# A change to a kernel

A Trainium2 kernel in raw Bass. Each change is traced through the code before it is run; then its result is given, and at the end why.

## The inputs

From the reference program:

~~~python
D_MODEL = 1024
BATCH = 1
SEQ = 512
DEPTH = 2
GRID_W = 64
Q_BLOCK = 128
N_BRANCHES = 4
BRANCH_WIDTH = 256
A_Q_HEADS = 4
A_KV_HEADS = 2
A_HEAD_DIM = 64
ROPE_THETA = 10000.0
SSM_HEADS = 4
SSM_HEAD_DIM = 64
SSM_GROUPS = 2
SSM_STATE = 128
SSM_CONV = 5
SSM_CHUNK = 128
DIFF_HEADS = 4
DIFF_QK_DIM = 32
DIFF_V_DIM = 64
REL_BUCKETS = 32
REL_MAX_DIST = 128
SGU_GROUPS = 4
SGU_GROUP_DIM = 64
SGU_CHUNK = 128
N_EXPERTS = 16
EC_CAPACITY = 2
D_FF_EXPERT = 1024
PLE_DIM = 256
EPS = 1e-6
IN_SIZES = (
    A_Q_HEADS * A_HEAD_DIM, A_KV_HEADS * A_HEAD_DIM, A_KV_HEADS * A_HEAD_DIM,
    SSM_HEADS * SSM_HEAD_DIM, SSM_HEADS * SSM_HEAD_DIM,
    SSM_GROUPS * SSM_STATE, SSM_GROUPS * SSM_STATE, SSM_HEADS, SSM_HEADS,
    DIFF_HEADS * 2 * DIFF_QK_DIM, DIFF_HEADS * 2 * DIFF_QK_DIM, DIFF_HEADS * DIFF_V_DIM,
    2 * SGU_GROUPS * SGU_GROUP_DIM,
)
IN_WIDTH = sum(IN_SIZES)
CONV_CH = SSM_HEADS * SSM_HEAD_DIM + 2 * SSM_GROUPS * SSM_STATE
N_MIXERS = 2
def setup_inputs(seed=0):
    out = dict(first_inputs(seed))
    for name, value in second_inputs(seed + 1).items():
        if name != "x":
            out[name + "_2"] = value
    return out
def setup_inputs(seed=0):
    import zlib
    import numpy as np
    out = dict(_drawn_inputs(seed))
    spreads = {}
    factors = {'g_qnorm': 6.839, 'g_knorm': 6.635, 'd_skip': 2.954, 'g_ple': 3.607, 'ffn_conv_b_2': 2.77}
    for name, (base, spread) in spreads.items():
        noise = np.random.default_rng([zlib.crc32(name.encode()), seed]).standard_normal(out[name].shape)
        drawn = base * np.exp(spread * noise) if base else spread * noise
        out[name] = __import__('jax').numpy.asarray(drawn.astype(out[name].dtype))
    for name, factor in factors.items():
        out[name] = (out[name] * factor).astype(out[name].dtype)
    return out
~~~

## The kernel

This version passes the check below. Parts that the changes do not touch are left out, as marked.

~~~python
import math
from contextlib import ExitStack, contextmanager
import concourse.bass as bass
import numpy as np
from concourse import mybir
F32 = mybir.dt.float32
F32R = mybir.dt.float32r
ALU = mybir.AluOpType
ACT = mybir.ActivationFunctionType
AXX = mybir.AxisListType.X
P = 128
S = 512
# ... lines 13 to 47 left out
    def ge(self, n):
        return self.sem, self.base + n
# ... lines 50 to 80 left out
class Tile:
    def __init__(self, srcs, groups, needs=None, pre_act=None, pre_dve=None, late_rest=False):
        self.srcs, self.groups, self.needs, self.pre_act, self.pre_dve = srcs, groups, needs, pre_act, pre_dve
        self.late_rest = late_rest
        self.elems = elements(srcs)
class Group:
    def __init__(self, steps, n, act=None, dve=None):
        self.steps, self.n, self.act, self.dve, self.needs, self.step_needs = steps, n, act, dve, None, {}
class Ring:
    def __init__(self, v, ctx, size, raw_slots, at=None):
        nc, sig = v.nc, v.sig
        def sb(name, i, dt):
            if at is None:
# ... lines 94 to 102 left out
        self.tiles, self.due, self.elems, self.summed = 0, {}, {}, {}
# ... lines 104 to 135 left out
class Dense:
    def __init__(self, v, ctx, tiles, raw_slots=3, banks=None, at=None, ring=None, first_banks=()):
        self.v, self.tiles = v, tiles
# ... lines 139 to 151 left out
        self.bank, self.before, last_in = [], [], {}
        for k in range(len(self.flat)):
            bank = first_banks[k] if k < len(first_banks) else banks[(k - len(first_banks)) % len(banks)]
            self.bank.append(bank)
            self.before.append(last_in.get(id(bank)))
# ... lines 157 to 159 left out
        for g in self.flat:
            a += g.act is not None
            d += g.dve is not None
# ... lines 163 to 177 left out
    def run(self, pool=None, after_load=None, side=None, lead=None, tail=None, following=()):
        v, tiles, first, flat, ring, n0 = self.v, self.tiles, self.first, self.flat, self.ring, self.n0
# ... lines 180 to 182 left out
        raw = lead is not None and lead.raw
# ... lines 184 to 273 left out
        def bank_free(pe, k):
            b = self.before[k]
            if b is None:
                for taken in v.bank_taken.get(id(self.bank[k]), ()):
# ... lines 278 to 382 left out
        def _(pe):
# ... lines 384 to 387 left out
            for n, t in enumerate(() if whole else tiles):
# ... lines 389 to 391 left out
                if t.needs:
                    pe.wait_ge(*t.needs)
# ... lines 394 to 404 left out
                for i, g in enumerate(t.groups):
                    k = first[n] + i
                    bank_free(pe, k)
                    if g.needs:
                        pe.wait_ge(*g.needs)
# ... lines 410 to 428 left out
class Norm:
# ... lines 430 to 492 left out
    def tail_act(self, act, k):
        kt = self.kt_of.get(k)
        if kt is not None and kt < KT - 1:
# ... lines 496 to 524 left out
class RawNorm(Norm):
# ... lines 526 to 547 left out
    def tail_act(self, act, k):
        kt = self.kt_of.get(k)
        if kt is not None and kt < self.in_tail:
            self.square(act, kt)
            self.raw_high(act, kt)
    def tail_dve(self, dve, k):
        kt = self.kt_of.get(k)
        if kt is not None and 1 <= kt <= self.rests_in_tail:
# ... lines 556 to 606 left out
class RawAddedNorm(RawFeatureNorm):
# ... lines 608 to 611 left out
    def tail_dve(self, dve, k):
        super().tail_dve(dve, k)
        kt = self.kt_of.get(k)
        if kt is not None and kt >= 2:
# ... lines 616 to 619 left out
class RouterNorm(Norm):
# ... lines 621 to 656 left out
    def tail_act(self, act, k):
        super().tail_act(act, k)
        if self.kt_of.get(k) == 6:
            act.wait_ge(*self.parts_summed.ge(1))
            act.activation(self.parts[:], self.v.ps[5][:], ACT.Copy).then_inc(*self.parts_copied.inc())
    def tail_pe(self, pe, k):
        kt = self.kt_of.get(k)
# ... lines 664 to 711 left out
class DoubleNorm(Norm):
    def __init__(self, v, turn, gains, sq, dense, groups):
        super().__init__(v, turn, gains, sq, dense, groups)
        self.second_sum, self.x_gained, self.pair_order = v.sig("second_sum"), v.sig("x_gained"), v.sig("double_norm_order")
# ... lines 716 to 721 left out
    def tail_pe(self, pe, k):
        kt = self.kt_of.get(k)
# ... lines 724 to 753 left out
    def gain_x(self, dve, kts):
        v = self.v
        dve.wait_ge(*self.rows.ge(2))
        for kt in kts:
            dve.scalar_tensor_tensor(out=v.x[:, kt, :], in0=v.x[:, kt, :], scalar=v.gains[:, 48 + kt:49 + kt], in1=v.ps[6][:],
                                     op0=ALU.mult, op1=ALU.mult).then_inc(*self.x_gained.inc())
class RawDoubleNorm(RawNorm, DoubleNorm):
    behind, in_tail, rests_in_tail, sums_row, spread_row = 1, 7, 6, 3, 7
    def tail_pe(self, pe, k):
        kt = self.kt_of.get(k)
        if kt is not None and kt >= 2:
# ... lines 765 to 824 left out
def out_tiles(v, w, a_hi, a_lo, kts=KT, needs=None):
    tiles = []
    for c in range(D // 256):
        groups = [Group([((kt * 256 + b * P, P), (a_hi[:, kt, :], a_lo[:, kt, :])) for kt in range(kts)], S, None, add_to_x(v, 2 * c + b)) for b in range(2)]
        tiles.append(Tile([(0, w_rows(w, c * 256, 256, kt=kts))], groups, needs=needs if c == 0 else None))
    return tiles
def k_part_tile(v, w, g, halves, needs):
    groups = [Group([((b * D + kt * P, P), halves[b]) for b in range(2)], S, None, add_to_x(v, kt)) for kt in range(KT)]
    return Tile([(0, w_rows(w, 0, D, k0=g * 256, kt=2))], groups, needs=needs)
# ... lines 834 to 1664 left out
def mixer(v, lead, turn):
# ... lines 1666 to 1696 left out
    tiles = [features(CU, [gelu_to(m.uv[:, b, :]) for b in range(2)]), features(CV, [gelu_to(m.uv[:, 2 + b, :]) for b in range(2)]),
             features(CDQ, [scaled_query(b) for b in range(2)]), features(CDK, [copy_to(m.dk[:, b, :]) for b in range(2)]),
             Tile([(0, w_rows(w_diff_dt, 0, 264))], [tokens_out(v, tb, 264, 264, diff_values_and_step(tb)) for tb in range(TB)]),
             features(CQ, [copy_to(m.q[:, b, :]) for b in range(2)]),
             features(CKV, [copy_to(m.kf[:]), copy_to(m.val[:].rearrange("p b c -> p (b c)"))])]
    tiles += [features(c0, [channel_to(2 * i + b) for b in range(2)]) for i, c0 in enumerate((CX, CB, CC))]
    tiles.append(features(CZ, [(z_tanh(b), z_gate(b)) for b in range(2)]))
# ... lines 1704 to 1719 left out
    for n in (3, 2, 0, 1):
        for blk in range(8):
            gate = features_out(v, 0, P, gate_tanh(i))
            proj = Group([((8 * P + kc * P, P), (m.br_hi[:, 2 * n + kc, :], m.br_lo[:, 2 * n + kc, :])) for kc in range(2)], S, None, merge(i, n, blk))
            proj.needs = branch_done[n] if blk == 0 else None
# ... lines 1725 to 1727 left out
    gate_adds = sum(g.dve is not None for t in tiles for g in t.groups)
    tiles += out_tiles(v, v.io["w_out"][layer, :, :].rearrange("a k n -> (a k) n"), m.m_hi, m.m_lo, needs=None)
# ... lines 1730 to 1757 left out
    if layer.start == 0:
        v.small_values.wire(tiles, 2)
        tiles[1].pre_act = tiles[1].pre_dve = lambda eng: eng.wait_ge(*v.constants_here)
        tiles[1].needs = v.constants_here
    dense = Dense(v, None, tiles, banks=v.ps[0:2], ring=v.ring, first_banks=v.ps[5:7] if lead.raw else ())
    m.dense = dense
    tiles[-4].groups[0].needs = sig("dve_took").ge(gate_adds - 1)
    tiles[-4].groups[0].step_needs[KT - 1] = sig("dve_took").ge(gate_adds)
    for t, n in ((11, 3), (19, 2), (27, 0), (35, 1)):
        tiles[t].groups[1].needs = {3: sig("sgu_lo"), 2: sig("diff_lo"), 0: sig("gqa_taken"), 1: sig("y_lo")}[n].ge(2)
    loads.gates_done, loads.merges_done = sig("group_summed").ge(gate_groups), sig("dve_took").ge(gate_adds)
    after = RouterNorm(v, turn, v.gain("g_moe"), m.gate, m.acc[:, 0, :], dense, range(len(dense.flat) - KT, len(dense.flat)))
    tiles[6].pre_dve = after.gain_router
# ... lines 1771 to 2275 left out
    tiles = []
# ... lines 2277 to 2280 left out
    after = next_norm(sq, dense, range(KT))
# ... lines 2282 to 2285 left out
    dense.run(lead=lead, tail=after, following=following, after_load=loads)
# ... lines 2287 to 2361 left out
        tiles = [{"g": gates, "v": vals, "d": downs}[kind][s] for kind, s in order]
# ... lines 2363 to 2366 left out
        after = next_norm(v.h_plain, dense, range(len(dense.flat) - KT, len(dense.flat)))
        dense.run(lead=lead, tail=after, following=following)
        return after
class ForgettingAttention:
    def __init__(self, v, ctx, dense_done):
# ... lines 2372 to 2385 left out
        (self.scored, self.maxed, self.exped, self.normed, self.probs_turned, self.copied, self.pv_done, self.hi_taken, self.lo_taken,
         self.rows_in, self.rows_masked, self.order) = (
            sig(n) for n in ("scores_ready", "max_ready", "exp_ready", "probs_ready", "probs_turned", "turned_copied", "pv_done",
                             "heads_hi_taken", "heads_lo_taken", "forget_rows_in", "forget_rows_masked", "side_dve_order"))
        self.units = []
        for g in range(4):
            for i in range(8):
                at, far = (9 + 8 * g + i, 1) if g < 3 else (33 + 2 * i, 2)
                self.units.append((g, i // 4, TB - 1 - i % 4, at, far))
    def pe_mid(self, pe, slot):
        pass
    def act_mid(self, act, slot):
        pass
    def at_step(self, slot, far):
        return [u for u, (_, _, _, at, f) in enumerate(self.units) if at + far * f == slot]
    def pe(self, pe, slot):
        for u in self.at_step(slot, 3):
            self.values(pe, u)
        for u in self.at_step(slot, 0):
            self.scores(pe, u)
        for u in self.at_step(slot, 2):
            self.turn(pe, u)
    def act(self, act, slot):
        for u in self.at_step(slot, 3):
            if self.units[u][2] == 0:
                self.take_high(act, u)
        for u in self.at_step(slot, 2):
            self.copies(act, u)
        for u in self.at_step(slot, 0):
            self.exps(act, u)
    def dve(self, dve, slot):
        for u in self.at_step(slot, 1):
            self.normalise(dve, u)
        for u in self.at_step(slot, 3):
            if self.units[u][2] == 0:
                self.take_low(dve, u)
        for u in self.at_step(slot, 0):
            self.maxima(dve, u)
    def scores(self, pe, u):
        g, b, qb, _, _ = self.units[u]
        keys = (qb + 1) * P
        if u % 8 == 0:
            pe.wait_ge(*self.dense_done(3 * g + 2))
        if u >= 1:
            pe.wait_ge(*self.maxed.ge(2 * u))
        for j in range(2):
            r = slice(64 * j, 64 * j + 64)
            pe.matmul(self.s_ps[j][:, 0:keys], self.q[g % 2][r, b, qb * P:(qb + 1) * P], self.k[g % 2][r, b, 0:keys], start=True, stop=True).then_inc(*self.scored.inc())
    def mask_rows(self, pool):
        for u, (g, b, qb, _, _) in enumerate(self.units):
            if u % 8 == 0:
                pool.wait_ge(*self.rows_in.ge(64 * (g + 1)))
            if u >= 1:
                pool.wait_ge(*self.maxed.ge(2 * u))
            rows = self.rows[g % 2][:, 2 * b:2 * b + 2, qb * P:(qb + 1) * P]
            pool.tensor_tensor(rows, rows, self.v.mask[:].unsqueeze(1).to_broadcast([P, 2, P]), ALU.add).then_inc(*self.rows_masked.inc())
    def maxima(self, dve, u):
        g, b, qb, _, _ = self.units[u]
        keys = (qb + 1) * P
        dve.wait_ge(*self.rows_masked.ge(u + 1))
        if u >= 3:
            dve.wait_ge(*self.probs_turned.ge(2 * (u - 2)))
        for j in range(2):
            dve.wait_ge(*self.scored.ge(2 * u + j + 1))
            dve.tensor_tensor_reduce(self.probs[u % 3][j][:, 0:keys], self.s_ps[j][:, 0:keys], self.rows[g % 2][:, 2 * b + j, 0:keys], -1.0, 3.0e38,
                                     ALU.add, ALU.min, self.nmax[u % 3][:, j:j + 1]).then_inc(*self.maxed.inc())
    def exps(self, act, u):
        keys = (self.units[u][2] + 1) * P
        for j in range(2):
            p = self.probs[u % 3][j][:, 0:keys]
            act.wait_ge(*self.maxed.ge(2 * u + j + 1))
            act.activation(p, p, ACT.Exp, bias=self.nmax[u % 3][:, j:j + 1], scale=-1.0, accum_out=self.total[u % 3][:, j:j + 1]).then_inc(*self.exped.inc())
    def normalise(self, dve, u):
        keys = (self.units[u][2] + 1) * P
        r = self.total[u % 3]
        dve.wait_ge(*self.exped.ge(2 * u + 2))
        dve.reciprocal(r[:, 2:4], r[:, 0:2]).then_inc(*self.order.inc())
        dve.wait_ge(*self.order.ge(u + 1))
        for j in range(2):
            p = self.probs[u % 3][j][:, 0:keys]
            dve.tensor_scalar(p, p, r[:, 2 + j:3 + j], None, ALU.mult).then_inc(*self.normed.inc())
# ... lines 2467 to 2472 stand in the diff
                last = pe.transpose(self.t_ps[j][:, kb * P:(kb + 1) * P], self.probs[u % 3][j][:, kb * P:(kb + 1) * P], self.v.ident[:])
            last.then_inc(*self.probs_turned.inc())
    def copies(self, act, u):
        nk = self.units[u][2] + 1
        if u >= 2:
            act.wait_ge(*self.pv_done.ge(u - 1))
        for j in range(2):
            act.wait_ge(*self.probs_turned.ge(2 * u + j + 1))
            act.activation(self.turned[u % 2][j][:, 0:nk, :], self.t_ps[j][:, 0:nk * P].rearrange("p (k q) -> p k q", q=P), ACT.Copy).then_inc(*self.copied.inc())
    def values(self, pe, u):
        g, b, qb, _, _ = self.units[u]
        pe.wait_ge(*self.copied.ge(2 * u + 2))
        if u % 8 == 0:
            pe.wait_ge(*self.dense_done(3 * g + 3))
        if qb == TB - 1 and u >= 4:
            pe.wait_ge(*self.lo_taken.ge(u // 4))
        for kb in range(qb + 1):
            for j in range(2):
                h = 2 * b + j
                last = pe.matmul(self.o_ps[64 * j:64 * j + 64, qb * P:(qb + 1) * P], self.val[g % 2][:, kb, h * 64:(h + 1) * 64], self.turned[u % 2][j][:, kb, :],
                                 start=(kb == 0), stop=(kb == qb))
        last.then_inc(*self.pv_done.inc())
    def take_high(self, act, u):
        act.wait_ge(*self.pv_done.ge(u + 1))
        act.activation(self.o_hi[:, u // 4, :], self.o_ps[:], ACT.Copy).then_inc(*self.hi_taken.inc())
    def take_low(self, dve, u):
        n = u // 4
        dve.wait_ge(*self.hi_taken.ge(n + 1))
        dve.tensor_tensor(self.o_lo[:, n, :], self.o_ps[:], self.o_hi[:, n, :].bitcast(F32), ALU.subtract).then_inc(*self.lo_taken.inc())
def fox_first(v):
    return [[(0, w_rows(v.io["att_w_in_2"][0], at, 256))] for at in (D, 0)]
def fox(v, lead, following, next_norm):
    nc, sig = v.nc, v.sig
    w, w_out = v.io["att_w_in_2"][0], v.io["att_w_out_2"][0]
    H = 16
    c = v.col2
    scratch = nc.dram_tensor("forget_scratch", [H, S], F32, kind="Internal").ap()
    with ExitStack() as ctx:
        tiles = []
        a = ForgettingAttention(v, ctx, lambda n: dense.act_done(n))
        t = [ctx.enter_context(nc.sbuf_tensor(v.name(f"f_tmp{i}"), [H, S], F32)) for i in range(3)]
        f_act, f_dve, rows_ready, rows_out = sig("forget_act"), sig("forget_dve"), sig("forget_rows"), sig("forget_rows_out")
        def scores_read(g):
            return a.scored.ge(16 * (g + 1))
        def keys_to(g, b):
            def take(act, ps):
                if g >= 2 and b == 0:
                    act.wait_ge(*scores_read(g - 2))
                return act.activation(a.k[g % 2][:, b, :], ps[:], ACT.Copy)
            return take
        def queries_to(g, b):
            return lambda act, ps: act.activation(a.q[g % 2][:, b, :], ps[:], ACT.Copy, scale=64.0 ** -0.5)
        def values_to(g, tb):
            def take(act, ps):
                if g >= 2 and tb == 0:
                    act.wait_ge(*a.pv_done.ge(8 * (g - 1)))
                return act.activation(a.val[g % 2][:, tb, :], ps[:, 0:256], ACT.Copy)
            return take
        def forget_sums(dve):
            dve.wait_ge(*dense.act_done(2))
            v.order(dve.tensor_scalar(t[0][:], t[0][:], c("b_f")[0:H, :], None, ALU.add))
            dve.scalar_tensor_tensor(out=t[1][:], in0=t[0][:], scalar=-1.0, in1=t[0][:], op0=ALU.mult, op1=ALU.max).then_inc(*f_dve.inc())
            v.order(dve.tensor_scalar(t[0][:], t[0][:], 0.0, None, ALU.min))
            dve.wait_ge(*f_act.ge(2))
            v.order(dve.tensor_tensor(t[2][:], t[2][:], t[0][:], ALU.subtract))
            dve.tensor_tensor_scan(t[1][:], t[2][:], v.ones[0:H, 0:1].to_broadcast([H, S]), 0.0, ALU.add, ALU.mult).then_inc(*rows_ready.inc())
        def forget_logs(act):
            act.wait_ge(*f_dve.ge(1))
            act.activation(t[1][:], t[1][:], ACT.Exp, scale=-1.0).then_inc(*f_act.inc())
            act.wait_ge(*f_act.ge(1))
            act.activation(t[2][:], t[1][:], ACT.Ln, bias=v.ones[0:H, 0:1]).then_inc(*f_act.inc())
        forget = Tile([(0, w_rows(v.io["w_forget"], 0, P))], [features_out(v, 0, P, lambda act, ps: act.activation(t[0][:], ps[0:H, :], ACT.Copy))])
        for g in range(4):
            tiles.append(Tile([(0, w_rows(w, D + g * 256, 256))], [features_out(v, b * P, 256, keys_to(g, b)) for b in range(2)]))
            tiles.append(Tile([(0, w_rows(w, g * 256, 256))], [features_out(v, b * P, 256, queries_to(g, b)) for b in range(2)]))
            if g == 0:
                tiles.append(forget)
            tiles.append(Tile([(0, w_rows(w, 2 * D + g * 256, 256))], [tokens_out(v, tb, 256, 256, values_to(g, tb)) for tb in range(TB)]))
        def gain(kts):
            return lambda dve: lead.gain_x(dve, kts)
        def forget_then_gain(dve):
            forget_sums(dve)
# ... lines 2555 to 2570 stand in the diff
                    h = 4 * g + i
                    sp.dma_start(a.rows[g % 2][:, i, :], scratch[h:h + 1, :].to_broadcast([P, S])).then_inc(*a.rows_in.dma())
        dense = Dense(v, None, tiles, banks=v.ps[0:3], ring=v.ring, first_banks=v.ps[3:5])
        after = next_norm(v.h_plain, dense, range(len(dense.flat) - KT, len(dense.flat)))
        dense.run(pool=a.mask_rows, after_load=forget_rows, side=a, lead=lead, tail=after, following=following)
        return after
class GatedRecurrence:
    C, NCH = 64, 8
    def __init__(self, v, ctx, dense_done):
        nc, sig = v.nc, v.sig
        def sb(name, shape, dt=F32):
            return ctx.enter_context(nc.sbuf_tensor(v.name(name), shape, dt))
        self.v, self.dense_done = v, dense_done
        two = range(2)
        self.work = sb("hgrn_work", [P, 8, S])
        self.q, self.f, self.b_sum = self.work[:, 0:2, :], self.work[:, 2:4, :], self.work[:, 4:6, :]
        self.o = self.work[:, 6:8, :]
        self.iv, self.gate = [sb(f"i_hgrn{i}", [P, TB, 256]) for i in two], [sb(f"hgrn_gate{i}", [P, 2, S]) for i in two]
        self.eb, self.enb, self.eend = [[sb(f"{n}{i}", [P, S]) for i in two] for n in ("exp_b", "exp_nb", "exp_end")]
        self.ks_t, self.masked = [sb(f"k_state_t{i}", [P, TB, P]) for i in two], [sb(f"a_masked{i}", [P, TB, P]) for i in two]
        self.state = [sb(f"state{i}", [P, self.NCH, P]) for i in two]
        self.rs = [sb(f"rs{i}", [P, S]) for i in two]
        self.o_hi, self.o_lo = sb("o_hi", [P, KT, S], F32R), sb("o_lo", [P, KT, S], F32R)
        self.decay, self.lb, self.gain = sb("chunk_decays", [P, 2, self.NCH]), sb("lower_bound", [P, 4, 8]), sb("gain_half", [P, 8])
        self.kt_ps, self.a_ps, self.u_ps, self.o_ps = v.ps[3], v.ps[4], v.ps[5:7], v.ps[7]
        (self.log_ok, self.b_ok, self.e_ok, self.ops_ok, self.a_ok, self.m_ok, self.kt_ok, self.ktc_ok, self.u_ok, self.st_ok, self.o_ok,
         self.oc_ok, self.sum_ok, self.ln_ok, self.rstd_ok, self.scaled, self.hi_taken, self.lo_taken, self.order_sig) = (
            sig(n) for n in ("logf_ready", "b_ready", "exps_ready", "operands_ready", "a_summed", "a_masked", "k_state_turned", "k_state_copied",
                             "updates_summed", "states_ready", "o_summed", "o_taken", "o_squares_summed", "o_logs", "o_rstd", "o_scaled",
                             "heads_hi_taken", "heads_lo_taken", "side_dve_order"))
    def pe_mid(self, pe, slot):
        g, step = self.steps(slot)
        if step == 6:
            for h in (2 * g, 2 * g + 1):
                self.square_sums(pe, h)
    def act_mid(self, act, slot):
        pass
    def steps(self, slot):
        if slot < 40:
            g, step = slot // 10 - 1, slot % 10
        else:
            g, step = 3, (slot - 40) // 2 if slot % 2 == 0 else None
        if g < 0 or step is None or step > 9:
            return None, None
        return g, step
    def pe(self, pe, slot):
        g, step = self.steps(slot)
        if g is None:
            return
        if step < 2:
            self.inner(pe, 2 * g + step)
        elif step < 4:
            self.updates(pe, 2 * g + step - 2)
        elif step < 6:
            self.outputs(pe, 2 * g + step - 4)
    def act(self, act, slot):
        g, step = self.steps(slot)
        if g is not None:
            if step < 2:
                self.copy_k_state(act, 2 * g + step)
            elif step in (4, 5):
                self.take_out(act, 2 * g + step - 4)
            elif step == 6:
                self.roots(act, g)
            elif step == 8:
                for h in (2 * g, 2 * g + 1):
                    self.take_high(act, h)
        if slot < 40 and slot % 10 == 4:
            self.logs(act, slot // 10)
        if slot < 40 and slot % 10 == 6:
            self.exps(act, slot // 10)
    def dve(self, dve, slot):
        g, step = self.steps(slot)
        if g is not None:
            if step < 2:
                self.mask(dve, 2 * g + step)
            elif step < 4:
                self.states(dve, 2 * g + step - 2)
            elif step == 7:
                for h in (2 * g, 2 * g + 1):
# ... lines 2651 to 2829 left out
        tiles = []
# ... lines 2831 to 2841 left out
        tiles[1].pre_act, tiles[1].pre_dve = bounds_act, bounds_dve
        dense = Dense(v, None, tiles, banks=v.ps[0:3], ring=v.ring, first_banks=v.ps[5:7])
        after = next_norm(v.h_plain, dense, range(len(dense.flat) - KT, len(dense.flat)))
        dense.run(side=r, lead=lead, tail=after, following=following)
        return after
def program(nc, io, out):
# ... lines 2848 to 2850 left out
    def name(n):
        names[n] = names.get(n, 0) + 1
# ... lines 2853 to 2855 left out
    with ctx:
# ... lines 2857 to 2884 left out
        DoubleNorm_signals = [v.sig(n) for n in ("second_sum", "x_gained", "double_norm_order")]
# ... lines 2886 to 3032 left out
~~~

## The check

Each version is built for the chip and then run in the instruction-level simulator with its race detector on. The run must end, and the outputs must be finite and agree with the reference within bounds. A version can fail by a data race, a semaphore race, a deadlock, NaN or inf, wrong values, a read of memory that it has not written, or a refusal by the build. The simulator fills memory that was never written with NaN and refuses most reads of bytes that still belong to an earlier tile.

## Change 1, to the kernel above

~~~diff
--- before.py
+++ after.py
@@ -2467,6 +2467,8 @@
     def turn(self, pe, u):
         for j in range(2):
             pe.wait_ge(*self.normed.ge(2 * u + j + 1))
+            if u == 0:
+                pe.wait_ge(*self.turn_bank_free)
             if u >= 1:
                 pe.wait_ge(*self.copied.ge(2 * u + j - 1))
             for kb in range(self.units[u][2] + 1):
@@ -2555,16 +2557,18 @@
             lead.gain_x(dve, range(4, 8))
         tiles[2].pre_dve = gain(range(0, 4))
         tiles[3].pre_act, tiles[3].pre_dve = forget_logs, forget_then_gain
-        tiles[4].needs = lead.x_gained.ge(8)
+        a.turn_bank_free = lead.x_gained.ge(8)
         for g in range(4):
             tiles.append(k_part_tile(v, w_out, g, [(a.o_hi[:, 2 * g + b, :], a.o_lo[:, 2 * g + b, :]) for b in range(2)], a.lo_taken.ge(2 * g + 2)))
         def forget_rows(sp, n):
-            if n == 4:
+            if n == 5:
                 sp.wait_ge(*rows_ready.ge(1))
                 sp.dma_start(scratch, t[1][:]).then_inc(*rows_out.dma())
                 sp.wait_ge(*rows_out.ge(16))
-            g = (n - 4) // 3
-            if n >= 4 and (n - 4) % 3 == 0 and g < 4:
+            g = {5: 0, 7: 1, 10: 2, 13: 3}.get(n)
+            if g is not None:
+                if g == 1:
+                    sp.wait_ge(*a.rows_in.ge(64))
                 if g >= 2:
                     sp.wait_ge(*a.maxed.ge(16 * (g - 1)))
                 for i in range(4):
~~~

### Trace

1. The hunks in order.
 - `turn`: for u = 0, an added PE wait on `self.turn_bank_free`, before the transposes into `t_ps`.
 - `tiles[4].needs` (PE, `x_gained` at 8) goes, and the same pair is stored as `a.turn_bank_free`.
 - `forget_rows`: the scratch store moves from load 4 to load 5, and row sets 0 to 3 go after loads 5, 7, 10, 13 instead of 4, 7, 10, 13.
 - Set 1 gains an SP wait on `rows_in` at 64.

2. Tile numbers: 0 K0, 1 Q0, 2 forget, 3 V0, 4 K1, 5 Q1, 6 V1, 7 K2. Groups: 0-1, 2-3, 4, 5-8, 9-10, 11-12, 13-16, 17-18. Unit 0 has `at` 9 and `far` 1: scores at slot 9, normalise at 10, turn at 11, values at 12.

3. Who needed the removed wait? `gain_x` reads `in1=v.ps[6][:]` on VectorE. The dense phase uses `v.ps[0:3]` plus `v.ps[3:5]` first, so K1's own groups do not write bank 6. The side banks `s_ps`, `t_ps`, `o_ps` are assigned in left-out lines. The new name places bank 6 in `t_ps`, but no printed line confirms it.

4. If bank 6 is in `t_ps`, is the first write ordered? `gain(range(0, 4))` and `gain_x(dve, range(4, 8))` give 8 increments of `x_gained`. PE waits for 8 before the transposes of u = 0, and the wait stands before both j = 0 and j = 1. Moreover `normed.ge(1)` comes from a VectorE instruction at slot 10, issued behind the tile 3 gains. The access is ordered by the explicit semaphore.

5. Values and the lead's spread row 7: `values` for u = 0 waits for `copied.ge(2)`, which follows the ScalarE copies after the turns. A write to bank 7 from there is therefore still behind `x_gained` 8. Scores of u = 0 are the one side write now free of it. They wait for `dense_done(2)`, which covers the evacuation of first banks 3 and 4. Only an `s_ps` holding bank 6 would collide, and that assignment is not printed.

6. Could the PE wait hang? VectorE at tile 3 runs `forget_sums`: it needs `act_done(2)` and two `f_act` increments, which ScalarE gives in `forget_logs` from `f_dve` 1. None of this needs a PE instruction of slot 11. `gain_x` needs `rows.ge(2)` from the lead. The wait is met.

7. Is the tuple stable? `lead.x_gained.ge(8)` is evaluated before `next_norm` is called, just as the removed `needs` was, and the attribute exists before `dense.run` emits `turn`. Later gains of x by `add_to_x` are on VectorE behind `gain_x`, with the ordering signals of the left-out code unchanged.

8. Does the later row load close a cycle? VectorE at slot 9 waits for `rows_masked` 1, Pool waits for `rows_in` 64, and SP now issues set 0 after load 5. With two raw slots, load 5 reuses the slot of tile 3, whose weights must be split before group 5. That does not depend on slot 9. SP then waits for `rows_ready`, produced in tile 3's `pre_dve`. Load 5 formerly stood behind that wait and is now ahead of it; load 6 stood behind it in both versions. No edge back to `maxima` appears in the printed lines.

9. Row values: set 0 reads `scratch` only after `rows_out.ge(16)`, still in the same callback, so the store has landed. The Trainium skill's DMA page says only the full increment shows this. For n = 5, 7, 10, 13 the map gives g = 0, 1, 2, 3; all other n give None, so every set is loaded once.

10. Semaphore counts: set 0 makes 4 × 16 = 64. Sets 0 and 1 are now two loads apart, and in-flight DMAs sharing a count could fill each other's 64. The new `rows_in.ge(64)` on SP finishes set 0 before set 1 is issued, so Pool's wait for 64 is met by set 0 alone.

11. Can set 2 mix with set 1's 128? Set 2 waits for `maxed` 16, which implies 64 only. Its place, load 10, depends on tile 8's raw slot, by left-out lines; set 1 is still after load 7, so this distance is unaltered. Set 3 waits for `maxed` 32, which implies 128. Overwrites of `rows[0]` and `rows[1]` remain behind the last maxima of their earlier readers.

12. The riskiest new freedom is PE running K1 and the first scores before the gains finish. `turn_bank_free` closes the bank 6 write, and `rows_in.ge(64)` closes the row count. The remaining doubt is the unseen assignment of `s_ps`. The forecast is a pass.

Verdict before the run: it passes the check (chance of passing: 83 in 100).

### Result

The version passed the check. It also gave the right result on a Trainium2 chip.

## Why change 1 passed

A near version failed with a semaphore race:

~~~text
SemaphoreRace: Pool (I-14885) waits for semaphore $176 diff_exped >= 106, which can be met by DVE (I-12227) (incremented it to 35), DVE (I-12260) (incremented it to 36), DVE (I-12302) (incremented it to 37), DVE (I-12344) (incremented it to 38), DVE (I-12386) (incremented it to 39), DVE (I-12428) (incremented it to 40), DVE (I-12470) (incremented it to 41), DVE (I-12512) (incremented it to 42), SP (I-14975) (incremented it to 58), SP (I-14976) (incremented it to 74), SP (I-14977) (incremented it to 90), SP (I-14978) (incremented it to 106) and also by DVE (I-12227) (incremented it to 35), DVE (I-12260) (incremented it to 36), DVE (I-12302) (incremented it to 37), DVE (I-12344) (incremented i [cut]
~~~

From that version to this one:

~~~diff
--- before.py
+++ after.py
@@ -2568,4 +2568,6 @@
             g = {5: 0, 7: 1, 10: 2, 13: 3}.get(n)
             if g is not None:
+                if g == 1:
+                    sp.wait_ge(*a.rows_in.ge(64))
                 if g >= 2:
                     sp.wait_ge(*a.maxed.ge(16 * (g - 1)))
~~~

The easiest place to break is `rows_in`. `mask_rows` on Pool waits for `rows_in.ge(64)` before it touches set 0, and each set adds 4 × 16 = 64 to the one semaphore. The map `{5: 0, 7: 1, 10: 2, 13: 3}` brings set 0 to two loads before set 1, where the earlier code had three. If set 1's DMAs are issued while set 0's are in flight, their partial increments can fill the 64 before all of set 0 has landed.

`if g == 1: sp.wait_ge(*a.rows_in.ge(64))` prevents that. SP issues set 1 only once set 0's full count has arrived, so set 0 alone can meet Pool's wait.

The near version lacks only those two lines. Its message has Pool waiting for 106, which is 42 + 64, with SP increments reaching 58, 74, 90 and 106. The second list of incrementers is cut before it names any SP increment, but the only two lines that differ hold set 1's DMAs behind set 0's full count, and with them the race is gone, so set 1's DMAs are the other way to meet the wait. The deciding rule is in the Trainium skill's DMA page: two DMAs in flight on one semaphore can fill each other's count. The message shows the checker enforces it. In the earlier kernel, with set 0 after load 4, the protection likely came from load pacing in left-out lines.

The trace in hindsight. The forecast was right. Step 10 decided it: 4 × 16 = 64 per set, loads 5 and 7 two apart, and the added SP wait before set 1. Step 8 rested on left-out lines: the printed `Dense` call passes `ring=v.ring`, so the ring's raw slots and the tile whose slot load 5 takes are not printed. Step 11 left the distance between sets 1 and 2 to left-out lines. Steps 3 and 5 left the assignment of `s_ps` and `t_ps` open. The passing check settles for the simulator that no deadlock, mixed count or bank fault follows. The chip run adds only that its result was right.

To carry over. When DMA batches that share one counting semaphore are moved closer together, check that each batch's full count is awaited before the next is issued, or that some other wait orders them, since later increments can otherwise meet the consumer's wait.
